# A change to a kernel

A Trainium2 kernel in raw Bass. Each change is traced through the code before it is run; then its result is given, and at the end why.

## The inputs

From the reference program:

~~~python
D_MODEL = 1024
BATCH = 1
SEQ = 512
DEPTH = 2
N_MIXERS = 2
N_GDN_LAYERS = (DEPTH + 1) // 2
N_DIFF_LAYERS = DEPTH // 2
GDN_HEADS = 8
GDN_DK = 128
GDN_DV = 128
GDN_QK = GDN_HEADS * GDN_DK
GDN_V = GDN_HEADS * GDN_DV
GDN_CONV = 4
GDN_CHUNK = 64
GDN_IN = 2 * GDN_QK + 2 * GDN_V + 2 * GDN_HEADS
DIFF_HEADS = 8
DIFF_HD = D_MODEL // (2 * DIFF_HEADS)
DIFF_IN = 3 * D_MODEL
DIFF_Q_BLOCK = 128
ROPE_THETA = 10000.0
FFN_HIDDEN = 2816
FFN_CONV = 3
DEEPNORM_ALPHA = (2.0 * DEPTH) ** 0.25
DEEPNORM_BETA = (8.0 * DEPTH) ** -0.25
LN_EPS = 1e-5
RMS_EPS = 1e-6
kernel_name = "hybrid_gdn_diffattn_convffn_deepnorm"
_drawn_inputs = setup_inputs
def setup_inputs(seed: int = 0) -> dict:
    key = jax.random.key(seed)
    ks = jax.random.split(key, 24)
    f32 = jnp.float32
    nrm = lambda k, shape, s: jax.random.normal(k, shape, f32) * s
    x = jax.random.normal(ks[0], (BATCH, SEQ, D_MODEL), f32)
    offset = jax.random.randint(ks[1], (BATCH, 1), 0, 4096, dtype=jnp.int32)
    positions = offset + jnp.arange(SEQ, dtype=jnp.int32)[None, :]
    ng, nd = N_GDN_LAYERS, N_DIFF_LAYERS
    conv_ch = 2 * GDN_QK + GDN_V
    dt = jnp.exp(jax.random.uniform(ks[2], (ng, GDN_HEADS), f32, math.log(1e-3), math.log(1e-1)))
    return {
        "x": x,
        "positions": positions,
        "gdn_w_in": nrm(ks[3], (ng, D_MODEL, GDN_IN), D_MODEL ** -0.5),
        "gdn_conv_w": nrm(ks[4], (ng, GDN_CONV, conv_ch), GDN_CONV ** -0.5),
        "gdn_a_log": jnp.log(jax.random.uniform(ks[5], (ng, GDN_HEADS), f32, 1.0, 16.0)),
        "gdn_dt_bias": dt + jnp.log(-jnp.expm1(-dt)),
        "gdn_norm_w": 1.0 + nrm(ks[6], (ng, GDN_DV), 0.02),
        "gdn_w_out": nrm(ks[7], (ng, GDN_V, D_MODEL), GDN_V ** -0.5 * DEEPNORM_BETA),
        "diff_w_in": nrm(ks[8], (nd, D_MODEL, DIFF_IN), D_MODEL ** -0.5),
        "diff_lam_q1": nrm(ks[9], (nd, DIFF_HD), 0.1),
        "diff_lam_k1": nrm(ks[10], (nd, DIFF_HD), 0.1),
        "diff_lam_q2": nrm(ks[11], (nd, DIFF_HD), 0.1),
        "diff_lam_k2": nrm(ks[12], (nd, DIFF_HD), 0.1),
        "diff_subln_w": 1.0 + nrm(ks[13], (nd, 2 * DIFF_HD), 0.02),
        "diff_w_out": nrm(ks[14], (nd, D_MODEL, D_MODEL), D_MODEL ** -0.5 * DEEPNORM_BETA),
        "ffn_w_up": nrm(ks[15], (DEPTH, D_MODEL, 2 * FFN_HIDDEN), D_MODEL ** -0.5),
        "ffn_conv_w": nrm(ks[16], (DEPTH, FFN_CONV, 2 * FFN_HIDDEN), FFN_CONV ** -0.5),
        "ffn_conv_b": nrm(ks[17], (DEPTH, 2 * FFN_HIDDEN), 0.01),
        "ffn_w_down": nrm(ks[18], (DEPTH, FFN_HIDDEN, D_MODEL), FFN_HIDDEN ** -0.5 * DEEPNORM_BETA),
        "ln_mix_g": 1.0 + nrm(ks[19], (DEPTH, D_MODEL), 0.02),
        "ln_mix_b": nrm(ks[20], (DEPTH, D_MODEL), 0.01),
        "ln_ffn_g": 1.0 + nrm(ks[21], (DEPTH, D_MODEL), 0.02),
        "ln_ffn_b": nrm(ks[22], (DEPTH, D_MODEL), 0.01),
    }
def setup_inputs(seed=0):
    import zlib
    import numpy as np
    out = dict(_drawn_inputs(seed))
    spreads = {}
    factors = {'gdn_norm_w': 24.165,
     'diff_lam_q1': 34.724,
     'diff_lam_k1': 50.096,
     'diff_lam_k2': 33.04,
     'diff_subln_w': 24.876,
     'ffn_conv_b': 8.0,
     'ln_mix_b': 3.1,
     'ln_ffn_b': 3.054,
     'diff_lam_q2': 8.0}
    for name, (base, spread) in spreads.items():
        noise = np.random.default_rng([zlib.crc32(name.encode()), seed]).standard_normal(out[name].shape)
        drawn = base * np.exp(spread * noise) if base else spread * noise
        out[name] = __import__('jax').numpy.asarray(drawn.astype(out[name].dtype))
    for name, factor in factors.items():
        out[name] = (out[name] * factor).astype(out[name].dtype)
    return out
~~~

## The kernel

This version passes the check below. Parts that the changes do not touch are left out, as marked.

~~~python
from contextlib import ExitStack
import itertools
import math
import numpy as np
import concourse.bass as bass
from concourse import mybir
F32 = mybir.dt.float32
F32R = mybir.dt.float32r
BF16 = mybir.dt.bfloat16
I32 = mybir.dt.int32
ALU = mybir.AluOpType
ACT = mybir.ActivationFunctionType
AX = mybir.AxisListType
ds = bass.ds
P = 128
T = 512
NT = T // P
D = 1024
KT = D // P
HEADS = 8
PAIRS = HEADS // 2
HD = 64
FFN = 2816
JT = FFN // P
DEPTH = 2
ALPHA = (2.0 * DEPTH) ** 0.25
LN_EPS = 1e-5
# ... lines 28 to 34 stand in the diff
WS = 4
LEVELS = [2, 4, 8, 16, 32, 64]
GDN_AHEAD = HEADS - 1
ATT_AHEAD = HEADS - 2
ATT_FILL = [(1, 0, 0), (3, 0, 1), (6, 0, 2), (8, 0, 3), (10, 1, 0), (11, 1, 1), (12, 1, 2), (13, 1, 3), (14, 0, 4),
            (14, 1, 4), (15, 0, 5), (15, 1, 5)]
HELD = WS
OUT_BANKS = [[(0, 1), (2, 3), (4, 6), (5, 7)], [(0, 1), (2, 3), (4, 5), (6, 7)], [(0, 1), (4, 5), (6, 7), (2, 3)],
             [(0, 1), (2, 3), (4, 5), (6, 7)]]
TURN_BANKS = [OUT_BANKS[1], OUT_BANKS[0], OUT_BANKS[1], OUT_BANKS[2]]
UP_BANKS = [(0, 1, 2, 3), (0, 1, 4, 5)]
POOL_TB = 2
C_GDN_IN = 0
C_GDN_OUT = C_GDN_IN + 4 * HEADS
# ... lines 49 to 61 left out
def numbered(keys):
    return {k: i + 1 for i, k in enumerate(keys)}, len(keys)
LV = [f"{k}{s}" for s in LEVELS for k in ("P", "T", "TT") if (k, s) != ("T", LEVELS[-1])]
PE_AT, PE_N = numbered(["kk", "qk", "kt", "lt", "vt"] + LV
                       + ["v0", "w", "S0", "v1", "S1", "v2", "S2", "v3", "o", "ms"])
DVE_AT, DVE_N = numbered(["L", "T0a", "T0", "A", "Rw", "kd", "Rv"] + LV + ["S0", "S1", "S2", "o1", "og", "hi", "lo"])
# ... lines 68 to 83 left out
def build(nc, a):
    ctx = ExitStack()
    with ctx:
        def sb(name, shape, dt=F32):
            return ctx.enter_context(nc.sbuf_tensor(name, shape, dt))
        def sem(name):
            return ctx.enter_context(nc.semaphore(name))
# ... lines 91 to 98 left out
        u_hi = sb("u_hi", [P, JT, T], F32R)
        u_lo = sb("u_lo", [P, JT, T], F32R)
# ... lines 101 to 104 left out
        ident = sb("ident", [P, P])
        upto = sb("upto", [P, P])
        after = sb("after", [P, P])
# ... lines 108 to 110 left out
        mean_h = sb("mean_h", [P, P])
# ... lines 112 to 130 left out
        std = sb("std", [P, NT])
# ... lines 132 to 135 left out
        def place(region, slot, name, shape, dt=F32):
            return nc.alloc_sbuf_tensor_at(name, shape, dt, offset=free_at[region] + slot * slot_bytes)
# ... lines 138 to 142 left out
        from_mid = place("uh0", 5, "from_mid", [P, P])
        gcol_t = place("uh0", 7, "gcol_t", [P, P])
        ang, turns = place("y", 4, "ang", [P, T]), place("y", 5, "turns", [P, T])
        pos_i = place("y", 6, "pos_i", [P, T], I32)
        lamp = place("y", 7, "lamp", [P, 2, HD])
        acc_a = place("y", 0, "acc_a", [P, 2, T])
        acc_b = place("y", 2, "acc_b", [P, 2, T])
        qT, kT, vT, gT = ([place("y", 4 * e + i, f"{n}T{e}", [P, T]) for e in BOTH] for i, n in enumerate("qkvg"))
        sq_q = place("uh", 13, "sq_q", [P, T])
        sq_k = place("ul", 13, "sq_k", [P, T])
        sq_qk = [sq_q, sq_k]
        def pair(name, slot, shape=(P, NT, P)):
            return [place("uh", slot, f"{name}0", list(shape)), place("ul", slot, f"{name}1", list(shape))]
        PB, ROW, KD, ER, DT, DD, LT, TM, TT, RW, RV, QD = (pair(n, i) for i, n in enumerate(
            ["PB", "ROW", "KD", "ER", "DT", "DD", "LT", "TM", "TT", "RW", "RV", "QD"]))
        WN, AT, LM = ROW, DT, DD
        S_V = pair("SV", 12, (P, 2, P))
        v_tok = place("y", 0, "v_tok", [P, NT, D])
        qk_raw = [place("uh", i, f"qk_raw{i}", [P, T]) for i in range(2)]
        rope1 = [place("uh", 2 + i, f"rope1{i}", [P, T]) for i in range(2)]
        rope2 = [place("uh", 4 + i, f"rope2{i}", [P, T]) for i in range(2)]
        qr = place("uh", 6, "qr", [P, T])
        kr = place("uh", 8, "kr", [P, T])
        vh = place("uh", 9, "vh", [P, NT, P])
        Eb = [[place("ul", 2 * i + c, f"Eb{i}{c}", [P, T]) for c in range(2)] for i in range(2)]
# ... lines 168 to 174 stand in the diff
        gdn_lo = [place("uh", 4 * i + 2, f"gdn_lo{i}", [P, SLOT], F32R) for i in range(3)] + [
            place("y", 2, "gdn_lo3", [P, SLOT], F32R)]
        att_hi = [place("y", 0, "att_hi0", [P, SLOT], F32R), place("y", 4, "att_hi1", [P, SLOT], F32R),
                  place("uh", 0, "att_hi2", [P, SLOT], F32R), place("uh", 4, "att_hi3", [P, SLOT], F32R)]
        att_lo = [place("y", 2, "att_lo0", [P, SLOT], F32R), place("y", 6, "att_lo1", [P, SLOT], F32R),
                  place("uh", 2, "att_lo2", [P, SLOT], F32R), place("uh", 11, "att_lo3", [P, SLOT], F32R)]
        def chunk_at(c):
            for base, hi, lo in ((C_GDN_OUT, gdn_hi, gdn_lo), (C_ATT_OUT, att_hi, att_lo)):
                if base + WS <= c < base + HEADS:
                    return hi[c - base - WS], lo[c - base - WS]
            return w_hi[:, c % WS, :], w_lo[:, c % WS, :]
        bank = [ctx.enter_context(nc.psum_tensor(f"bank{i}", [P, T], F32)) for i in range(8)]
        def X(e, i):
            return bank[2 + 3 * e + i]
        raw_loaded = [sem(f"raw_loaded{i}") for i in range(RAW)]
        hi_ready, lo_ready, chunk_done = sem("hi_ready"), sem("lo_ready"), sem("chunk_done")
        bank_read = [sem("bank_read0"), sem("bank_read1")]
        x_loaded = [sem(f"x_loaded{i}") for i in range(NT)]
        params_loaded, rope_loaded, stored = sem("params_loaded"), sem("rope_loaded"), sem("stored")
        wab_loaded, wab_zero, gb_loaded = sem("wab_loaded"), sem("wab_zero"), sem("gb_loaded")
        rows_stored, row_loaded = sem("rows_stored"), sem("row_loaded")
        masks_ready, eps_ready = sem("masks_ready"), sem("eps_ready")
        turned = sem("turned")
        x_split = sem("x_split")
        x_hi_ready = sem("x_hi_ready")
        vec_turned, vec_ready = sem("vec_turned"), sem("vec_ready")
        ab_psum, ab_dve, ab_act = sem("ab_psum"), sem("ab_dve"), sem("ab_act")
        rope_dve, rope_act = sem("rope_dve"), sem("rope_act")
        lam_dve, lam_act = sem("lam_dve"), sem("lam_act")
        in_act, in_dve, in_sums = sem("in_act"), sem("in_dve"), sem("in_sums")
        d_pe, d_dve, d_act, d_pool = sem("d_pe"), sem("d_dve"), sem("d_act"), sem("d_pool")
        tb_done, ln_act, ln_dve, ln_pool = sem("tb_done"), sem("ln_act"), sem("ln_dve"), sem("ln_pool")
        f_act, f_dve = sem("f_act"), sem("f_dve")
        v_psum, v_out = sem("v_psum"), sem("v_out")
# ... lines 209 to 215 stand in the diff
            eng.wait_ge(bank_read[r % 2], half_t + 2)
        def wait_done(eng, stage, tb, half):
            kind, count = DONE[stage, tb, half]
            eng.wait_ge(tb_done if kind == "half" else chunk_done, count)
        def fcw(l, j, t):
            return vec[:, l, ds(j * 2 * JT + t, 1)] if j < 2 else vec[:, 2, ds(l * 2 * JT + t, 1)]
        def fcb(l, t):
            return vec[:, 3, ds(l * 2 * JT + t, 1)]
        def gcw(j, t):
            return vec[:, 4, ds(j * 24 + t, 1)]
# ... lines 226 to 228 left out
        att_w = small[:, 5:6]
        bias_rms = eps[:, 0:1]
        bias_ln = eps[:, 1:2]
        bias_rms_small = eps[:, 2:3]
# ... lines 233 to 235 left out
        def tile_of(w, col):
            return w[:, ds(col, P)].rearrange("(k p) n -> p k n", p=P)
        def split_hi(act, base, it, r):
# ... lines 239 to 242 left out
            nc.scalar.activation(w_hi[:, s, :], raw[:, (base + r) % RAW, :], ACT.Copy).then_inc(hi_ready, 1)
        def split_lo(dve, base, it, r):
            s = (base + r) % WS
            dve.wait_ge(hi_ready, base + WS * it + r + 1)
            nc.vector.tensor_tensor(w_lo[:, s, :], raw[:, (base + r) % RAW, :], w_hi[:, s, :].bitcast(F32),
                                    ALU.subtract).then_inc(lo_ready, 1)
        def hold_hi(act, c, free):
            act.wait_ge(raw_loaded[c % RAW], 16 * (c // RAW + 1))
            act.wait_ge(*free)
            nc.scalar.activation(chunk_at(c)[0][:, :], raw[:, c % RAW, :], ACT.Copy).then_inc(hi_ready, 1)
        def hold_lo(dve, c):
            dve.wait_ge(hi_ready, c + 1)
            hi, lo = chunk_at(c)
            nc.vector.tensor_tensor(lo[:, :], raw[:, c % RAW, :], hi[:, :].bitcast(F32),
                                    ALU.subtract).then_inc(lo_ready, 1)
# ... lines 258 to 373 left out
        def _(pool):
            m = [0]
            def made(ins):
                m[0] += 1
                ins.then_inc(masks_ready, 1)
# ... lines 379 to 421 left out
            with pool.Fori(0, PAIRS) as it:
                for e in BOTH:
# ... lines 424 to 428 left out
                    pool.wait_ge(in_dve, 1 + ID_N * h + ID["q norm"])
                    nc.gpsimd.tensor_tensor(QD[e][:, :, :], qT[e][:, :].rearrange("p (n t) -> p n t", n=NT),
                                            ER[e][:, :, :], ALU.mult).then_inc(d_pool, 1)
                    pool.wait_ge(d_dve, D_DVE0 + h * DVE_N + DVE_AT["A"])
                    nc.gpsimd.tensor_tensor(AT[e][:, :, :], AT[e][:, :, :], rep(upto[:, :]),
                                            ALU.mult).then_inc(d_pool, 1)
                    pool.wait_ge(d_act, from_act + ACT_AT["LT"])
                    nc.gpsimd.tensor_tensor(TT[e][:, :, :], LT[e][:, :, :], rep(level1T[:, :]),
                                            ALU.mult).then_inc(d_pool, 1)
# ... lines 438 to 470 left out
        def _(act):
            def hi(j, tb):
# ... lines 473 to 485 left out
            nc.scalar.activation(wab_hi[:, :, 0:2 * HEADS], w_ab[:, :, :], ACT.Copy).then_inc(wab_act, 1)
# ... lines 487 to 492 left out
            nc.scalar.activation(abT[0:2 * HEADS, :], bank[2][0:2 * HEADS, :], ACT.Copy).then_inc(abT_act, 1)
# ... lines 494 to 500 left out
            nc.scalar.activation(z, z, ACT.Exp, scale=-1.0).then_inc(ab_act, 1)
            nc.scalar.activation(ab[:, 1, :, HEADS:], b_in, ACT.Exp, scale=-1.0).then_inc(ab_act, 1)
            act.wait_ge(ab_act, 1)
            nc.scalar.activation(z, z, ACT.Ln, bias=ones[:, 0:1]).then_inc(ab_act, 1)
            nc.scalar.activation(heads_row[:, 0, :], heads_row[:, 0, :], ACT.Exp).then_inc(ab_act, 1)
            act.wait_ge(ab_dve, 5)
            nc.scalar.activation(b_in, ab[:, 1, :, HEADS:], ACT.Ln).then_inc(ab_act, 1)
            act.wait_ge(ab_psum, 6)
            nc.scalar.activation(bege[:, :, :], bank[2][:, 64:96].rearrange("p (n h) -> p n h", n=NT),
                                 ACT.Exp).then_inc(ab_act, 1)
            nc.scalar.activation(kdecs[:, :, :], bank[2][:, 96:128].rearrange("p (n h) -> p n h", n=NT),
                                 ACT.Exp).then_inc(ab_act, 1)
            act.wait_ge(lam_dve, 2)
            nc.scalar.activation(small[:, 2:4], small[:, 0:2], ACT.Exp).then_inc(lam_act, 1)
            def tap(h, r):
                act.wait_ge(chunk_done, 4 * h + r + 1)
                act.wait_ge(in_act, 1 + IA_N * h + (IA["q silu"] if r == 3 else 0))
                nc.scalar.activation(scr[:, r % 2, :], bank[r % 2][:, :], ACT.Copy,
                                     scale=gcw(3, (r - 1) * 8 + h)).then_inc(in_act, 1)
            def silu(h, e, r):
# ... lines 521 to 523 left out
                if r < 3:
                    act.wait_ge(in_act, 1 + IA_N * h + IA["qk"[r - 1] + " silu"])
                    nc.scalar.activation(sq_qk[r - 1][:, :], dst[:, :], ACT.Square).then_inc(in_act, 1)
            def norm_ln(h, e, i):
                act.wait_ge(in_sums, 2 * h + i + 1)
                nc.scalar.activation(sq_qk[i][:, :], X(e, i)[:, :], ACT.Ln, bias=bias_rms).then_inc(in_act, 1)
            def norm_exp(h, i):
                act.wait_ge(in_act, 1 + IA_N * h + IA["qk"[i] + " ln"])
                nc.scalar.activation(sq_qk[i][:, :], sq_qk[i][:, :], ACT.Exp, scale=-0.5).then_inc(in_act, 1)
            def step(h, e, more):
# ... lines 534 to 539 left out
                for dst, col, sign, key in ((DD, neg_col, 1.0, "DDr"), (DT, gcol, -1.0, "DTr")):
                    for n in range(NT):
                        ins = nc.scalar.activation(dst[e][:, n, :], ROW[e][:, n, :], ACT.Relu,
                                                   bias=col[:, n, ds(h, 1)], scale=sign)
                    ins.then_inc(d_act, 1)
                for dst, key in ((DD, "DDr"), (DT, "DTr")):
                    act.wait_ge(d_act, 1 + h * ACT_N + ACT_AT[key])
                    nc.scalar.activation(dst[e][:, :, :], dst[e][:, :, :], ACT.Exp, scale=-1.0).then_inc(d_act, 1)
                for n in range(NT):
                    ins = nc.scalar.activation(ER[e][:, n, :], ROW[e][:, n, :], ACT.Exp, bias=gmid[:, n, ds(h, 1)])
                ins.then_inc(d_act, 1)
                silu(h, e, 3)
                pe("lt")
                nc.scalar.activation(LT[e][:, :, :], v3(X(e, 0)), ACT.Copy).then_inc(d_act, 1)
# ... lines 554 to 566 left out
                nc.scalar.activation(S_V[e][:, 1, :], X(e, 1)[:, 0:P], ACT.Copy).then_inc(d_act, 1)
                pe("w")
                nc.scalar.activation(WN[e][:, :, :], v3(X(e, 0)), ACT.Copy, scale=-1.0).then_inc(d_act, 1)
                if more:
                    silu(h + 1, 1 - e, 2)
                for n in range(1, NT):
                    pe(f"v{n}")
                    nc.scalar.activation(S_V[e][:, 1, :], X(e, 1)[:, n * P:(n + 1) * P], ACT.Copy).then_inc(d_act, 1)
# ... lines 575 to 577 left out
                nc.scalar.activation(PB[e][:, :, :].rearrange("p n t -> p (n t)"), X(e, 2)[:, :],
                                     ACT.Square).then_inc(d_act, 1)
# ... lines 580 to 584 left out
                nc.scalar.activation(rms, X(e, 0)[:, :], ACT.Ln, bias=bias_rms).then_inc(d_act, 1)
# ... lines 586 to 589 left out
                nc.scalar.activation(rms, rms, ACT.Exp, scale=-0.5).then_inc(d_act, 1)
            split_hi(act, C_GDN_IN, 0, 3)
            act.wait_ge(ab_psum, 7)
            nc.scalar.activation(gcol_t[0:NT * HEADS, :], bank[2][0:NT * HEADS, 192:192 + P], ACT.Copy).then_inc(ab_act, 1)
# ... lines 594 to 610 left out
            def deviation(i, tb):
                act.wait_ge(ln_dve, LN_N * i + LN["mv", tb])
                nc.scalar.activation(std[:, tb:tb + 1], mv[:, tb, 1:2], ACT.Sqrt, bias=bias_ln).then_inc(ln_act, 1)
# ... lines 614 to 632 left out
            def split_up(l, r):
# ... lines 634 to 636 left out
                nc.scalar.activation(w_hi[:, c % WS, :], raw[:, c % RAW, :], ACT.Copy).then_inc(hi_ready, 1)
# ... lines 638 to 655 left out
            def ffn(l):
                def tiles(it):
                    for r in range(4):
# ... lines 659 to 666 left out
                        nc.scalar.activation(acc, b[:, :], ACT.Identity, bias=fcb(l, t),
                                             scale=fcw(l, 2, t)).then_inc(f_act, 1)
# ... lines 669 to 671 left out
                        else:
                            act.wait_ge(f_dve, 1 + 4 * p + 3)
                            nc.scalar.activation(u_hi[:, ds(2 * it + s, 1), :].rearrange("p a t -> p (a t)"), acc,
                                                 ACT.Copy).then_inc(f_act, 1)
# ... lines 676 to 683 left out
            for tb in range(NT):
                for half in range(2):
                    wait_done(act, ST_V, tb, half)
                    nc.scalar.activation(v_tok[:, tb, half * T:(half + 1) * T], bank[2 * tb + half][:, :],
                                         ACT.Copy).then_inc(v_out, 1)
            def take(g, kind):
                act.wait_ge(chunk_done, C_QK + 2 * g + kind + 1)
                if not (isinstance(g, int) and g == 0):
                    act.wait_ge(rope_pool, 2 * g + kind - 1)
                nc.scalar.activation(qk_raw[kind][:, :], bank[kind][:, :], ACT.Copy,
                                     scale=(HD ** -0.5 if kind == 0 else 1.0)).then_inc(bank_read[kind], 1)
            def step(it, r):
                h = 2 * it + r
                more = not (isinstance(h, int) and h == HEADS - 1)
                def exps(qb):
                    W = (qb + 1) * P
                    for c in range(2):
                        act.wait_ge(t_dve, 1 + h * TD_N + TD["max", qb, c])
                        nc.scalar.activation(Eb[qb % 2][c][:, 0:W], bank[4 + 2 * (qb % 2) + c][:, 0:W], ACT.Exp,
                                             bias=att_col[:, qb % 2, 0, c:c + 1],
                                             accum_out=att_col[:, qb % 2, 1, c:c + 1]).then_inc(t_act, 1)
                def turned_p(qb):
# ... lines 706 to 721 stand in the diff
                turned_p(0)
                if not more:
                    split_hi(act, C_QK, it, 2 * r + 5)
                exps(2)
                turned_p(1)
                if not more:
# ... lines 728 to 730 left out
                if more:
                    split_hi(act, C_QK, it, 2 * r + 4)
                    take(h + 1, 0)
                else:
                    hold_hi(act, C_ATT_OUT + 5, (v_head, HEADS))
                turned_p(3)
# ... lines 737 to 749 stand in the diff
            step(0, 0)
            with act.Fori(0, PAIRS - 1) as it:
# ... lines 752 to 757 stand in the diff
        @block.vector
        def _(dve):
            nc.vector.memset(eps[:, 0:1], RMS_EPS)
            nc.vector.memset(eps[:, 2:3], RMS_EPS * SMALL * SMALL)
            nc.vector.memset(small[:, :], 0.0)
# ... lines 763 to 767 left out
            def lo(j, tb):
                for half in range(2):
                    dve.wait_ge(x_hi_ready, stage_x(j, tb, half))
                    nc.vector.tensor_tensor(tokens(x_lo, tb, half), turned_bank(j, tb, half),
                                            tokens(x_hi, tb, half).bitcast(F32), ALU.subtract).then_inc(x_split, 1)
            lo(0, 0)
            lo(0, 1)
            split_lo(dve, 0, 0, 0)
            lo(0, 2)
            lo(0, 3)
            split_lo(dve, 0, 0, 1)
            dve.wait_ge(wab_act, 1)
            nc.vector.tensor_tensor(wab_lo[:, :, 0:2 * HEADS], w_ab[:, :, :], wab_hi[:, :, 0:2 * HEADS].bitcast(F32),
                                    ALU.subtract).then_inc(wab_dve, 1)
# ... lines 782 to 784 left out
            nc.vector.tensor_scalar(ang[:, :], ang[:, :], inv_f[:, 0:1], None, ALU.mult).then_inc(rope_dve, 1)
            def table(t, shift, k):
                dve.wait_ge(rope_dve, k)
                nc.vector.tensor_scalar(turns[:, :], ang[:, :], 1.0 / TWO_PI, shift, ALU.mult, ALU.add).then_inc(rope_dve, 1)
                dve.wait_ge(rope_dve, k + 1)
                nc.vector.tensor_scalar(turns[:, :], turns[:, :], ROUND, ROUND, ALU.add, ALU.subtract).then_inc(rope_dve, 1)
# ... lines 791 to 815 left out
            nc.vector.scalar_tensor_tensor(z, a_in, -1.0, a_in, ALU.mult, ALU.max).then_inc(ab_dve, 1)
# ... lines 817 to 821 left out
            nc.vector.reciprocal(beta[:, :, :], ab[:, 1, :, HEADS:]).then_inc(ab_dve, 1)
# ... lines 823 to 825 left out
            nc.vector.scalar_tensor_tensor(gdec[:, :, :], a_in, -1.0,
                                           heads_row[:, 0, :].unsqueeze(1).to_broadcast([P, NT, HEADS]),
                                           ALU.mult, ALU.mult).then_inc(ab_dve, 1)
# ... lines 829 to 832 left out
            nc.vector.tensor_tensor(neg_col[:, :, :], ab[:, 0, :, HEADS:], gcol[:, :, :], ALU.subtract).then_inc(ab_dve, 1)
            dve.wait_ge(ab_act, 7)
            nc.vector.tensor_tensor(bege[:, :, :], bege[:, :, :], beta[:, :, :], ALU.mult).then_inc(ab_dve, 1)
            for i in range(2):
                ins = nc.vector.tensor_tensor(lamp[:, i, :], lamv[:, 2 * i, :], lamv[:, 2 * i + 1, :], ALU.mult)
            ins.then_inc(lam_dve, 1)
# ... lines 839 to 841 left out
            nc.vector.tensor_tensor(small[:, 6:7], small[:, 3:4], small[:, 2:3], ALU.subtract).then_inc(lam_dve, 1)
# ... lines 843 to 845 left out
            nc.vector.tensor_scalar(att_w, att_nw, (1.0 - LAM_INIT) * SMALL, None, ALU.mult).then_inc(lam_dve, 1)
            def tap(h, r, j):
# ... lines 848 to 853 left out
                ins = nc.vector.scalar_tensor_tensor(acc[:, sh:T], bank[r % 2][:, 0:T - sh], gcw(3 - sh, i * 8 + h),
                                                     acc[:, sh:T], ALU.mult, ALU.add)
                ins.then_inc(in_dve if j < 2 else bank_read[r % 2], 1)
            def norms(h, e):
                for i, name in enumerate("qk"):
                    dve.wait_ge(in_act, 1 + IA_N * h + IA[name + " exp"])
                    x = (qT, kT)[i][e]
                    nc.vector.scalar_tensor_tensor(x[:, :], sq_qk[i][:, :], P ** -0.5 if i == 0 else 1.0, x[:, :],
                                                   ALU.mult, ALU.mult).then_inc(in_dve, 1)
            def step(h, e, more):
# ... lines 864 to 875 left out
                def masked(i):
                    pe(f"P{LEVELS[i]}")
                    nc.vector.tensor_tensor(PB[e][:, :, :], v3(X(e, 0)), rep(level[:, i + 1, :]),
                                            ALU.mult).then_inc(d_dve, 1)
# ... lines 880 to 890 left out
                nc.vector.tensor_tensor(LM[e][:, :, :], v3(X(e, 0)), DD[e][:, :, :], ALU.mult).then_inc(d_dve, 1)
                own("L")
                nc.vector.tensor_tensor(TM[e][:, :, :], LM[e][:, :, :], rep(level[:, 0, :]), ALU.mult).then_inc(d_dve, 1)
                own("T0a")
                nc.vector.tensor_tensor(TM[e][:, :, :], TM[e][:, :, :], rep(ident[:, :]), ALU.add).then_inc(d_dve, 1)
                pe("qk")
                act("DT")
                nc.vector.tensor_tensor(AT[e][:, :, :], v3(X(e, 1)), DT[e][:, :, :], ALU.mult).then_inc(d_dve, 1)
                pe("kt")
                nc.vector.tensor_tensor(RW[e][:, :, :], v3(X(e, 2)), bc(bege), ALU.mult).then_inc(d_dve, 1)
                nc.vector.tensor_tensor(KD[e][:, :, :], v3(X(e, 2)), bc(kdecs), ALU.mult).then_inc(d_dve, 1)
                pe("vt")
                nc.vector.tensor_tensor(RV[e][:, :, :], v3(X(e, 1)), bc(beta), ALU.mult).then_inc(d_dve, 1)
# ... lines 904 to 953 left out
                out, slot = TM[e][:, :, :].rearrange("p n t -> p (n t)"), ds(h, 1)
                u = u_hi[:, slot, :].rearrange("p a t -> p (a t)")
                dve.wait_ge(d_act, 1 + h * ACT_N + ACT_AT["rms"])
                nc.vector.tensor_tensor(TM[e][:, :, :], v3(X(e, 2)), LT[e][:, :, :], ALU.mult).then_inc(d_dve, 1)
                own("o1")
                nc.vector.scalar_tensor_tensor(out, out, gdn_nw, gT[e][:, :], ALU.mult, ALU.mult).then_inc(d_dve, 1)
# ... lines 960 to 962 left out
                nc.vector.tensor_tensor(u_lo[:, slot, :].rearrange("p a t -> p (a t)"), out, u.bitcast(F32),
                                        ALU.subtract).then_inc(d_dve, 1)
# ... lines 965 to 994 left out
            def scaled(i, tb):
                y, mean, rstd = x_tok[:, tb, :], mv[:, tb, 0:1], std[:, tb:tb + 1]
                if tb >= POOL_TB:
                    if tb == POOL_TB:
                        dve.wait_ge(gb_loaded, 32 * (i + 1))
                    nc.vector.scalar_tensor_tensor(y, y, mean, gb[:, 0, :], ALU.subtract, ALU.mult).then_inc(ln_dve, 1)
                dve.wait_ge(ln_act, NT * i + tb + 1)
                nc.vector.reciprocal(rstd, rstd).then_inc(ln_dve, 1)
                dve.wait_ge(ln_dve, LN_N * i + LN["inv", tb])
                if tb < POOL_TB:
                    nc.vector.tensor_scalar(y, y, mean, rstd, ALU.subtract, ALU.mult).then_inc(ln_dve, 1)
# ... lines 1006 to 1053 left out
            def ffn(l):
                def tiles(it):
                    for r in range(4):
# ... lines 1057 to 1065 left out
                        nc.vector.scalar_tensor_tensor(acc[:, 1:T], b[:, 0:T - 1], fcw(l, 1, t),
                                                       acc[:, 1:T], ALU.mult, ALU.add).then_inc(f_dve, 1)
# ... lines 1068 to 1071 left out
                        if not gate:
                            wait_read(dve, 1, T_UP[l] // 2 + 2 * it + s)
                            nc.vector.tensor_tensor(acc, acc_a[:, s, :], acc, ALU.mult).then_inc(f_dve, 1)
                            dve.wait_ge(f_act, 1 + 4 * p + 4)
                            slot = ds(2 * it + s, 1)
                            nc.vector.tensor_tensor(u_lo[:, slot, :].rearrange("p a t -> p (a t)"), acc,
                                                    u_hi[:, slot, :].rearrange("p a t -> p (a t)").bitcast(F32),
                                                    ALU.subtract).then_inc(f_dve, 1)
# ... lines 1080 to 1088 left out
            def rope(g, kind):
                name = "qk"[kind]
                last = R_DVE0 + RD_N * g
                dve.wait_ge(rot_pe, 2 * g + kind + 1)
                nc.vector.tensor_tensor(rope2[kind][:, :], bank[4 + kind][:, :], sin[:, :], ALU.mult).then_inc(rope_head, 1)
                dve.wait_ge(rope_head, last + RD["rope2 " + name])
                dve.wait_ge(rope_pool, 2 * g + kind + 1)
                dst = (qr, kr)[kind]
# ... lines 1097 to 1118 stand in the diff
                more = not (isinstance(h, int) and h == HEADS - 1)
                def own(*key):
                    dve.wait_ge(t_dve, 1 + h * TD_N + TD[key])
                def maxima(qb):
                    for c in range(2):
# ... lines 1124 to 1127 left out
                def mix(qb):
# ... lines 1129 to 1131 left out
                    nc.vector.reciprocal(col[:, 2, :], col[:, 1, :]).then_inc(t_dve, 1)
                    own("rec", qb)
                    nc.vector.tensor_scalar(e1, e1, col[:, 2, 1:2], neg_lam, ALU.mult, ALU.mult).then_inc(t_dve, 1)
                    own("e1", qb)
                    nc.vector.scalar_tensor_tensor(Pm[qb % 2][:, 0:W], e0, col[:, 2, 0:1], e1, ALU.mult,
                                                   ALU.add).then_inc(t_dve, 1)
                rope(h, 1)
# ... lines 1139 to 1146 stand in the diff
                mix(1)
# ... lines 1148 to 1155 stand in the diff
                    split_lo(dve, C_QK, it, 2 * r + 4)
                else:
                    hold_lo(dve, C_ATT_OUT + 4)
# ... lines 1159 to 1167 stand in the diff
                nc.vector.tensor_scalar(att_o[:, :], bank[3][:, :], ROOT_MAX, -ROOT_MAX, ALU.min,
                                        ALU.max).then_inc(n_dve, 1)
                if not more:
                    hold_lo(dve, C_ATT_OUT + 6)
            rope(0, 0)
            step(0, 0)
            with dve.Fori(0, PAIRS - 1) as it:
# ... lines 1175 to 1183 stand in the diff
            down(1)
        @block.tensor
        def _(pe):
            def turn(j, tb):
                for half in range(2):
                    for q in range(4):
                        k = 4 * half + q
                        ins = nc.tensor.transpose(bank[TURN_BANKS[j][tb][half]][:, q * P:(q + 1) * P],
                                                  x_tok[:, tb, k * P:(k + 1) * P], ident[:, :])
                    ins.then_inc(turned, 1)
# ... lines 1194 to 1203 left out
            def unit(i, tb, k, c, K, hi, lo, held, done):
                pe.wait_ge(lo_ready, c + 1)
                tok, (high, low) = slice(tb * P, (tb + 1) * P), chunk_at(c)
                for half in range(2):
# ... lines 1208 to 1210 left out
                    ins = nc.tensor.matmul(out, lo[:, k, tok], high[:, cols], start=False, stop=(k == K - 1))
                    if held and half == 1:
                        ins.then_inc(chunk_done, 1)
                    elif done:
                        ins.then_inc(tb_done, 1)
            def block_products(b, s, k, last, cols=slice(0, T)):
                hi, lo = (w[:, s, k * P:(k + 1) * P] for w in (w_hi, w_lo))
# ... lines 1218 to 1220 left out
                ins = nc.tensor.matmul(out, lo, x_hi[:, k, cols], start=False, stop=last)
                if last and cols.stop == T:
                    ins.then_inc(chunk_done, 1)
# ... lines 1224 to 1230 left out
            def square_sum(h, e, i):
                pe.wait_ge(in_act, 1 + IA_N * h + IA["qk"[i] + " sq"])
# ... lines 1233 to 1235 left out
            def step(h, e, more):
# ... lines 1237 to 1242 left out
                def fill(p0, p1):
                    if more:
                        project(h + 1, p0, p1)
                    else:
                        for q in range(p0 * 2 * GDN_AHEAD // (4 * KT), p1 * 2 * GDN_AHEAD // (4 * KT)):
                            if q == 0:
                                pe.wait_ge(bank_read[0], T_UP[0] // 2 + 1)
                                pe.wait_ge(bank_read[1], T_UP[0] // 2 + 1)
                            if q == 1:
                                pe.wait_ge(d_act, 1 + (HEADS - 1) * ACT_N)
                                pe.wait_ge(d_dve, D_DVE0 + (HEADS - 1) * DVE_N)
                            if q == 2 * GDN_AHEAD - 2:
                                pe.wait_ge(d_dve, D_DVE0 + h * DVE_N)
                            mixer_unit(0, q % 2, q // 2)
                def four(i, lhsT, rhs, turn=False):
                    for n in range(NT):
                        out = X(e, i)[:, n * P:(n + 1) * P]
                        if turn:
                            ins = nc.tensor.transpose(out, lhsT(n), ident[:, :])
                        else:
                            ins = nc.tensor.matmul(out, lhsT(n), rhs(n), start=True, stop=True)
                    ins.then_inc(d_pe, 1)
                def part(i, lhsT, rhs, s, h):
                    for n in range(NT):
                        c = slice(n * P, (n + 1) * P)
                        ins = nc.tensor.matmul(halves(X(e, i)[:, c], s, h), lhsT[e][:, n, :], halves(rhs[e][:, n, :], s, h),
                                               start=True, stop=True)
                    ins.then_inc(d_pe, 1)
# ... lines 1271 to 1276 left out
                pe.wait_ge(in_dve, 1 + ID_N * h + ID["k norm"])
# ... lines 1278 to 1313 left out
                S, V = S_V[e][:, 0, :], S_V[e][:, 1, :]
                for n in range(NT):
                    c = slice(n * P, (n + 1) * P)
                    ins = nc.tensor.matmul(X(e, 1)[:, c], TT[e][:, n, :], RV[e][:, n, :], start=True, stop=(n == 0))
                    if n > 0:
                        dve(f"S{n - 1}")
                        ins = nc.tensor.matmul(X(e, 1)[:, c], WN[e][:, n, :], S, start=False, stop=True)
                    ins.then_inc(d_pe, 1)
# ... lines 1322 to 1353 left out
            for k in range(KT):
                nc.tensor.matmul(bank[2][:, :], wab_hi[:, k, :], x_hi[:, k, :], start=(k == 0), stop=False)
                nc.tensor.matmul(bank[2][:, :], wab_hi[:, k, :], x_lo[:, k, :], start=False, stop=False)
                ins = nc.tensor.matmul(bank[2][:, :], wab_lo[:, k, :], x_hi[:, k, :], start=False, stop=(k == KT - 1))
            ins.then_inc(ab_psum, 1)
            pe.wait_ge(params_loaded, 16 * N_PARAMS)
            for i in range(5):
                nr = VEC_ROWS[i]
                nc.tensor.transpose(bank[3 + i][:, 0:nr], rows[0:nr, i, :], ident[0:nr, 0:nr]).then_inc(vec_turned, 1)
            pe.wait_ge(abT_act, 1)
            for i in range(NT):
                ins = nc.tensor.transpose(bank[2][:, 16 * i:16 * i + 16], abT[0:16, i * P:(i + 1) * P],
                                          ident[0:16, 0:16])
            ins.then_inc(ab_psum, 1)
# ... lines 1368 to 1377 left out
            nc.tensor.transpose(bank[2][0:NT * HEADS, 192:192 + P], gcol[:, :, :].rearrange("p n h -> p (n h)"),
                                ident[:, :]).then_inc(ab_psum, 1)
# ... lines 1380 to 1467 left out
                    if k == 0:
                        pe.wait_ge(lo_ready, C_QK + 2 * g + kind + 1)
                        pe.wait_ge(bank_read[kind], T_QK // 2 + g + 1)
                    block_products(kind, (C_QK + 2 * odd + kind) % WS, k, k == KT - 1)
            def rotate(g, kind):
# ... lines 1473 to 1481 stand in the diff
                def dve(*key):
                    pe.wait_ge(t_dve, 1 + h * TD_N + TD[key])
                def act(*key):
                    pe.wait_ge(t_act, 1 + h * TA_N + TA[key])
                def fill(p0, p1):
                    if last:
                        for q in range(len(ATT_FILL)):
                            if p0 <= ATT_FILL[q][0] < p1:
                                if q == 0:
                                    pe.wait_ge(bank_read[0], T_UP[1] // 2 + 1)
                                    pe.wait_ge(bank_read[1], T_UP[1] // 2 + 1)
                                if ATT_FILL[q][1:] == (1, 0):
                                    act("exp", 2, 1)
                                mixer_unit(1, *ATT_FILL[q][1:])
                    else:
                        project_qk(h + 1, (r + 1) % 2, p0, p1)
                def scores(qb):
# ... lines 1499 to 1501 left out
                    for c in range(2):
                        half = slice(P // 2 * c, P // 2 * (c + 1))
# ... lines 1504 to 1508 left out
                def turn(qb):
                    dve("Pm", qb)
                    if qb > 0:
                        act("PT", qb - 1)
                    for kb_ in range(qb + 1):
                        c = slice(kb_ * P, (kb_ + 1) * P)
                        ins = nc.tensor.transpose(bank[2][:, c], Pm[qb % 2][:, c], ident[:, :])
                    ins.then_inc(t_pe, 1)
# ... lines 1517 to 1539 stand in the diff
                scores(3)
                values(1)
                fill(8, 10)
                turn(2)
                fill(10, 11)
                values(2)
                fill(11, 13)
# ... lines 1547 to 1549 left out
                fill(13, 15)
                values(3)
                fill(15, 16)
                act("PT", NT - 1)
            pe.wait_ge(v_out, 2)
            project_qk(0, 0, 0, 2 * KT)
            pe.wait_ge(v_out, 2 * NT)
            rotate(0, 0)
            step(0, 0)
            with pe.Fori(0, PAIRS - 1) as it:
# ... lines 1560 to 1566 stand in the diff
            for k in (HEADS - 2, HEADS - 1):
                pe.wait_ge(n_dve, ND_N * (k + 1))
                for tb in range(3):
                    mixer_unit(1, tb, k)
            mixer_rest(1)
            ffn_start(1)
            ffn(1)
            down(1)
TA, TA_N = numbered([("exp", 0, 0), ("exp", 0, 1), ("exp", 1, 0), ("exp", 1, 1), ("PT", 0), ("exp", 2, 0), ("exp", 2, 1),
                     ("PT", 1), ("exp", 3, 0), ("exp", 3, 1), ("PT", 2), ("PT", 3)])
def mixed(qb):
    return [("rec", qb), ("e1", qb), ("Pm", qb)]
def highest(qb):
    return [("max", qb, c) for c in range(2)]
TD, TD_N = numbered([*highest(0), *highest(1), *mixed(0), *mixed(1), *highest(2), *highest(3), *mixed(2), *mixed(3)])
# ... lines 1582 to 1588 stand in the diff
N_PARAMS = DEPTH * 4 + 2 + 4 + 2 + 4
N_MASKS = 2 + 1 + 2 + 2 + 4 + 1 + 1 + 3 * 7 + 2 + 2 + 2 + 3
AB_DVE = 12
def finished():
    last = [C_GDN_OUT + HEADS - 1, C_DOWN[0] + JT - 1, C_V + KT - 1, C_ATT_OUT + HEADS - 1, C_DOWN[1] + JT - 1]
# ... lines 1594 to 1603 left out
LN, LN_N = numbered([(key, tb, *rest) for tb in range(NT) for key, *rest in
                     [("z", 0), ("z", 1), ("bn", 0), ("bn", 1), ("mv",)]
                     + ([("inv",), ("n",)] if tb < POOL_TB else [("c",), ("inv",), ("y", 0), ("y", 1)])])
LP, LP_N = numbered([(key, tb) for tb in range(POOL_TB) for key in ("g", "b")])
# ... lines 1608 to 1625 left out
~~~

## The check

Each version is built for the chip and then run in the instruction-level simulator with its race detector on. The run must end, and the outputs must be finite and agree with the reference within bounds. A version can fail by a data race, a semaphore race, a deadlock, NaN or inf, wrong values, a read of memory that it has not written, or a refusal by the build. The simulator fills memory that was never written with NaN and refuses most reads of bytes that still belong to an earlier tile.

## Change 1, to the kernel above

~~~diff
--- before.py
+++ after.py
@@ -28,7 +28,7 @@
 RMS_EPS = 1e-6
 F32_MAX = float(np.finfo(np.float32).max)
 ROOT_MAX = 1.8446e19
-SMALL = 2.0 ** -32
+SMALL = 2.0 ** -8
 LAM_INIT = 0.8 - 0.6 * math.exp(-0.3)
 SLOT = 1024
 RAW = 2
@@ -168,7 +168,7 @@
         Pm = [place("ul", 4 + i, f"Pm{i}", [P, T]) for i in range(2)]
         PTs = [place("ul", 6 + i, f"PTs{i}", [P, T]) for i in range(2)]
         att_sq = place("ul", 8, "att_sq", [P, T])
-        att_std = place("ul", 9, "att_std", [P, T])
+        att_rms = place("ul", 9, "att_rms", [P, 2, NT])
         att_o = place("ul", 10, "att_o", [P, T])
         att_col = place("ul", 11, "att_col", [P, 2, 3, 2])
         gdn_hi = [place("uh", 4 * i, f"gdn_hi{i}", [P, SLOT], F32R) for i in range(3)] + [place("y", 0, "gdn_hi3", [P, SLOT], F32R)]
@@ -209,7 +209,7 @@
         wab_act, wab_dve, abT_act = sem("wab_act"), sem("wab_dve"), sem("abT_act")
         t_pe, t_dve, t_act, v_head = sem("t_pe"), sem("t_dve"), sem("t_act"), sem("v_head")
         rot_pe, rope_pool, rope_head = sem("rot_pe"), sem("rope_pool"), sem("rope_head")
-        n_sq, n_sum, n_std, n_dve = sem("n_sq"), sem("n_sum"), sem("n_std"), sem("n_dve")
+        n_pe, n_act, n_dve = sem("n_pe"), sem("n_act"), sem("n_dve")
         def halves(x, s, h):
             return x.rearrange("p (b h j) -> p b h j", h=2, j=s)[:, :, h, :]
         def wait_read(eng, r, half_t):
@@ -706,16 +706,10 @@
                     W = (qb + 1) * P
                     act.wait_ge(t_pe, 1 + h * TP_N + TP["turn", qb])
                     nc.scalar.activation(PTs[qb % 2][:, 0:W], bank[2][:, 0:W], ACT.Copy).then_inc(t_act, 1)
-                def norm(g):
-                    act.wait_ge(n_sum, g + 1)
-                    nc.scalar.activation(att_std[:, :], bank[2][:, :], ACT.Ln, bias=bias_rms_small,
-                                         scale=SMALL * SMALL).then_inc(n_std, 1)
-                    act.wait_ge(n_std, 2 * g + 1)
-                    nc.scalar.activation(att_std[:, :], att_std[:, :], ACT.Exp, scale=-0.5).then_inc(n_std, 1)
-                if not (isinstance(h, int) and h == 0):
-                    norm(h - 1)
                 exps(0)
                 exps(1)
+                if not (isinstance(h, int) and h == 0):
+                    out_hi(h - 1)
                 split_hi(act, C_QK, it, 2 * r + 3)
                 if not more:
                     split_hi(act, C_QK, it, 2 * r + 4)
@@ -737,13 +731,21 @@
                 if not more:
                     hold_hi(act, C_ATT_OUT + 6, (rope_head, R_DVE0 + RD_N * h + RD["kr"]))
                     hold_hi(act, C_ATT_OUT + 7, (rope_head, R_DVE0 + RD_N * h + RD["kr"]))
-                act.wait_ge(n_dve, ND_N * h + ND["oc"])
-                nc.scalar.activation(att_sq[:, :], att_o[:, :], ACT.Square).then_inc(n_sq, 1)
                 if more:
                     take(h + 1, 1)
-                if not more:
-                    norm(h)
-            nc.scalar.preload_act_table_set("natural_log_exp_and_others")
+                act.wait_ge(n_dve, ND_N * h + ND["oc"])
+                for qb in range(NT):
+                    c = slice(qb * P, (qb + 1) * P)
+                    ins = nc.scalar.activation(att_sq[:, c], att_o[:, c], ACT.Square, scale=P ** -0.5,
+                                               accum_out=att_rms[:, 0, qb:qb + 1])
+                ins.then_inc(n_act, 1)
+                act.wait_ge(n_act, NA_N * h + NA["sq"])
+                nc.scalar.activation(att_rms[:, 1, :], att_rms[:, 0, :], ACT.Sqrt, bias=bias_rms_small,
+                                     scale=SMALL * SMALL).then_inc(n_act, 1)
+            def out_hi(h):
+                act.wait_ge(n_pe, h + 1)
+                nc.scalar.activation(u_hi[:, ds(h, 1), :].rearrange("p a t -> p (a t)"), bank[3][:, :], ACT.Copy,
+                                     scale=att_w).then_inc(n_act, 1)
             take(0, 0)
             split_hi(act, C_QK, 0, 2)
             take(0, 1)
@@ -752,6 +754,7 @@
                 for r in (1, 2):
                     step(it, r)
             step(0, HEADS - 1)
+            out_hi(HEADS - 1)
             mixer_out(1)
             ffn(1)
             down(1)
@@ -1097,22 +1100,23 @@
                 nc.vector.tensor_tensor(dst[:, :], rope1[kind][:, :], rope2[kind][:, :], ALU.add).then_inc(rope_head, 1)
             def n_own(h, name):
                 dve.wait_ge(n_dve, ND_N * h + ND[name])
-            def guarded(h):
-                dve.wait_ge(n_std, 2 * h + 2)
-                nc.vector.scalar_tensor_tensor(att_std[:, :], bank[2][:, :], F32_MAX / P, att_std[:, :], ALU.is_le,
-                                               ALU.mult).then_inc(n_dve, 1)
-            def weighted(h):
-                n_own(h, "rw")
-                nc.vector.scalar_tensor_tensor(att_o[:, :], att_o[:, :], att_w, att_std[:, :], ALU.mult,
-                                               ALU.mult).then_inc(n_dve, 1)
-            def split_out(h):
+            def normed(h):
+                ms, rstd = att_rms[:, 0, :], att_rms[:, 1, :]
+                dve.wait_ge(n_act, NA_N * h + NA["std"])
+                nc.vector.reciprocal(rstd, rstd).then_inc(n_dve, 1)
+                n_own(h, "inv")
+                nc.vector.scalar_tensor_tensor(rstd, ms, F32_MAX / P, rstd, ALU.is_le, ALU.mult).then_inc(n_dve, 1)
+                n_own(h, "flag")
+                for qb in range(NT):
+                    block_o = att_o[:, qb * P:(qb + 1) * P]
+                    ins = nc.vector.tensor_scalar(block_o, block_o, rstd[:, qb:qb + 1], None, ALU.mult)
+                ins.then_inc(n_dve, 1)
+            def out_lo(h):
                 slot = ds(h, 1)
-                u = u_hi[:, slot, :].rearrange("p a t -> p (a t)")
-                n_own(h, "o")
-                nc.vector.tensor_copy(u, att_o[:, :]).then_inc(n_dve, 1)
-                n_own(h, "hi")
-                nc.vector.tensor_tensor(u_lo[:, slot, :].rearrange("p a t -> p (a t)"), att_o[:, :], u.bitcast(F32),
-                                        ALU.subtract).then_inc(n_dve, 1)
+                dve.wait_ge(n_act, NA_N * h + NA["hi"])
+                nc.vector.scalar_tensor_tensor(u_lo[:, slot, :].rearrange("p a t -> p (a t)"), bank[3][:, :], att_w,
+                                               u_hi[:, slot, :].rearrange("p a t -> p (a t)").bitcast(F32),
+                                               ALU.mult, ALU.subtract).then_inc(n_dve, 1)
             def step(it, r):
                 h = 2 * it + r
                 first = isinstance(h, int) and h == 0
@@ -1139,8 +1143,10 @@
                 maxima(0)
                 maxima(1)
                 if not first:
-                    guarded(h - 1)
+                    normed(h - 1)
                 mix(0)
+                if not first:
+                    out_lo(h - 1)
                 split_lo(dve, C_QK, it, 2 * r + 3)
                 if not more:
                     split_lo(dve, C_QK, it, 2 * r + 4)
@@ -1148,8 +1154,6 @@
                 maxima(2)
                 if not more:
                     split_lo(dve, C_QK, it, 2 * r + 5)
-                if not first:
-                    weighted(h - 1)
                 maxima(3)
                 mix(2)
                 if more:
@@ -1159,9 +1163,6 @@
                 mix(3)
                 if not more:
                     hold_lo(dve, C_ATT_OUT + 5)
-                if not first:
-                    split_out(h - 1)
-                    n_own(h - 1, "lo")
                 if more:
                     rope(h + 1, 0)
                 dve.wait_ge(t_pe, 1 + h * TP_N + TP["pv"])
@@ -1175,9 +1176,8 @@
                 for r in (1, 2):
                     step(it, r)
             step(0, HEADS - 1)
-            guarded(HEADS - 1)
-            weighted(HEADS - 1)
-            split_out(HEADS - 1)
+            normed(HEADS - 1)
+            out_lo(HEADS - 1)
             hold_lo(dve, C_ATT_OUT + 7)
             mixer_out(1)
             ffn(1)
@@ -1473,9 +1473,12 @@
                 wait_read(pe, kind, T_QK // 2 + g)
                 nc.tensor.matmul(bank[4 + kind][:, :], swap[:, :], qk_raw[kind][:, :], start=True,
                                  stop=True).then_inc(rot_pe, 1)
-            def mean_square(h):
-                pe.wait_ge(n_sq, h + 1)
-                nc.tensor.matmul(bank[2][:, :], mean_h[:, :], att_sq[:, :], start=True, stop=True).then_inc(n_sum, 1)
+            def turned_out(h):
+                pe.wait_ge(n_dve, ND_N * h + ND["o"])
+                for qb in range(NT):
+                    c = slice(qb * P, (qb + 1) * P)
+                    ins = nc.tensor.transpose(bank[3][:, c], att_o[:, c], ident[:, :])
+                ins.then_inc(n_pe, 1)
             def step(it, r):
                 h = 2 * it + r
                 last = isinstance(h, int) and h == HEADS - 1
@@ -1517,23 +1520,26 @@
                 def values(qb):
                     act("PT", qb)
                     for kb_ in range(qb + 1):
-                        ins = nc.tensor.matmul(bank[3][:, qb * P:(qb + 1) * P], vh[:, kb_, :],
-                                               PTs[qb % 2][:, kb_ * P:(kb_ + 1) * P], start=(kb_ == 0),
-                                               stop=(kb_ == qb))
+                        ins = nc.tensor.matmul(bank[3][:, qb * P:(qb + 1) * P], PTs[qb % 2][:, kb_ * P:(kb_ + 1) * P],
+                                               vh[:, kb_, :], start=(kb_ == 0), stop=(kb_ == qb))
                     if qb == NT - 1:
                         ins.then_inc(t_pe, 1)
+                first = isinstance(h, int) and h == 0
                 fill(0, 1)
-                if not (isinstance(h, int) and h == 0):
-                    mean_square(h - 1)
                 rotate(h, 1)
                 fill(1, 3)
                 pe.wait_ge(rope_head, R_DVE0 + RD_N * h + RD["kr"])
                 scores(0)
                 scores(1)
-                fill(3, 6)
+                fill(3, 5)
+                if not first:
+                    turned_out(h - 1)
+                fill(5, 6)
                 turn(0)
                 scores(2)
                 pe.wait_ge(v_head, h + 1)
+                if not first:
+                    pe.wait_ge(n_dve, ND_N * (h - 1) + ND["lo"])
                 values(0)
                 fill(6, 8)
                 turn(1)
@@ -1560,7 +1566,7 @@
                 for r in (1, 2):
                     step(it, r)
             step(0, HEADS - 1)
-            mean_square(HEADS - 1)
+            turned_out(HEADS - 1)
             pe.wait_ge(t_act, 1 + (HEADS - 1) * TA_N + TA["exp", 3, 1])
             for k in range(ATT_AHEAD):
                 mixer_unit(1, 2, k)
@@ -1582,7 +1588,8 @@
 TP, TP_N = numbered([("sc", 0, 0), ("sc", 0, 1), ("sc", 1, 0), ("sc", 1, 1), ("turn", 0), ("sc", 2, 0), ("sc", 2, 1),
                      ("turn", 1), ("sc", 3, 0), ("sc", 3, 1), ("turn", 2), ("turn", 3), "pv"])
 RD, RD_N = numbered(["rope2 q", "qr", "rope2 k", "kr"])
-ND, ND_N = numbered(["oc", "rw", "o", "hi", "lo"])
+ND, ND_N = numbered(["oc", "inv", "flag", "o", "lo"])
+NA, NA_N = numbered(["sq", "std", "hi"])
 D_DVE0 = 1 + DVE_N
 R_DVE0 = 1 + RD_N
 VEC_ROWS = [90, 88, 88, 88, 96]
~~~

### Trace

1. Hunks in order.
- `SMALL` becomes 2^-8. It feeds `eps[:, 2:3]` and `att_w`.
- `att_std` [P,T] at ul 9 becomes `att_rms` [P,2,NT].
- Semaphores `n_sq`, `n_sum`, `n_std` become `n_pe`, `n_act`.
- ScalarE: `norm` is removed and `out_hi(h-1)` is added after `exps(1)`, ahead of `split_hi(... 2*r+3)`. Four Squares with `accum_out` and a Sqrt close the step. The table preload goes.
- VectorE: `normed` and `out_lo` replace `guarded`, `weighted`, `split_out`. `out_lo(h-1)` sits after `mix(0)`, ahead of `split_lo(... 2*r+3)`.
- TensorE: `turned_out` replaces `mean_square`. `values` swaps its operands. `fill(3,6)` is cut into `fill(3,5)`, `turned_out(h-1)`, `fill(5,6)`. A wait on `n_dve` "lo" is added before `values(0)`.
- Tables: `ND` is [oc, inv, flag, o, lo], `NA` is [sq, std, hi].

2. Layout. `matmul(bank[3][:, qb block], PTs[...], vh[:, kb_, :])` computes `lhsT.T @ rhs` = P[q,k] @ v, so each 128-column block holds tokens by features. The mean over features is now a free-axis sum per block, which is what `accum_out` into `att_rms[:, 0, qb]` gives. `transpose(bank[3][:, c], att_o[:, c], ident)` restores features by tokens, where `att_w` is a per-partition scalar. The layout is consistent.

3. Scale and overflow. Sqrt(2^-16·ms + 2^-16·eps), then a reciprocal, gives 2^8/rms, and `att_w` carries 2^-8. Clamped values square to at most 3.40255e38; divided by 128 and summed over 128 they stay below 3.4028e38. The `is_le` flag at `F32_MAX / P` multiplies a finite reciprocal by 0 or 1. No inf appears here.

4. Counts on `n_act`. ScalarE order is sq(0)=1, std(0)=2, hi(0)=3, sq(1)=4, and so on, matching `NA_N * h + NA[...]`. `n_dve`: oc(0)=1, inv=2, flag=3, o=4, lo=5, oc(1)=6. Each semaphore has one incrementing engine, so no wait can be met by a foreign increment.

5. Bank 3. Is it overwritten while still being read? `turned_out(h-1)` waits for "o", which follows "oc" on VectorE, the last reader of the `values` output. ScalarE reads after `n_pe`, VectorE after `NA["hi"]`, and `values(0)` waits for "lo". The readers and writers are chained. After the last head, `pe.wait_ge(n_dve, ND_N * (k + 1))` with k = 7 needs 40 = lo(7) before `mixer_rest(1)`.

6. `att_rms` reuse. Squares of head h+1 wait for oc(h+1), which is issued after o(h) and lo(h) have been counted in the same semaphore. VectorE's first read of `att_rms` follows "std", so both rows are written.

7. The removed `mean_square` also made TensorE wait on `n_sq`, and through it on lo(h-2). For mixer units with k up to 5 in the last step, the new wait in step 6, 5·5+5 = 30, covers lo(5). That ordering survives.

8. Middle step, h = 3: can the three engines block one another? TensorE reaches `turned_out(2)` after `fill(3,5)`. That fill is `project_qk(4, ...)` on kind 0, whose `lo_ready` wait stands at k == 0, in `fill(0,1)`, for chunk C_QK+8. That chunk was split in step 2 by `2 * r + 4`. VectorE needs std(2), given at the end of ScalarE's step 2. ScalarE's `out_hi(2)` waits for `n_pe` 3, which TensorE gives without needing step 3's own `split_hi`. Kind 1 (chunk C_QK+9) is first needed in `fill(8,10)`, after `turned_out`. The middle step runs.

9. Last step, h = 7 (`step(0, 7)`, so it = 0, r = 7). Here `fill` runs `ATT_FILL` entries instead. `fill(0,1)` has none; `fill(1,3)` takes (1,0,0), a unit on chunk C_ATT_OUT+0; `fill(3,5)` takes (3,0,1), that is `mixer_unit(1, 0, 1)`, token block 0, k = 1, on chunk C_ATT_OUT+1. Its body is `unit`, which opens with `pe.wait_ge(lo_ready, c + 1)`.

10. Who supplies that chunk? Query and key chunks are C_QK..C_QK+15 (two per head), and the last step's splits 2r+3, 2r+4, 2r+5 = 17, 18, 19 precede the held chunks C_ATT_OUT+4 and up, so C_ATT_OUT = C_QK+16. The constants' own lines are left out, but these indices fix the value. Step 6 (it = 2, r = 2) splits 4·2+7 = 15 and 4·2+8 = 16. So chunk 17 = C_ATT_OUT+1 is split only in step 7 by `split_lo(dve, C_QK, it, 2 * r + 3)`.

11. Where does that split now stand? On VectorE: `normed(6)`, `mix(0)`, `out_lo(6)`, then the split. `out_lo(6)` waits for `n_act` 3·6+3 = 21, the "hi" of head 6. On ScalarE: `exps(0)`, `exps(1)`, `out_hi(6)`, then `split_hi` of 17. `out_hi(6)` waits for `n_pe` 7. `n_pe` 7 comes from `turned_out(6)` on TensorE, which is issued after `fill(3,5)`.

12. The cycle: TensorE in `fill(3,5)` waits for `lo_ready` C_ATT_OUT+2. VectorE cannot reach that split because `out_lo(6)` waits for ScalarE's hi(6). ScalarE cannot reach it because `out_hi(6)` waits for `turned_out(6)`, which sits behind the blocked TensorE wait. Could any earlier increment satisfy `lo_ready`? Each chunk adds 1 in order from VectorE only, and 16 is the highest index split so far, so the count is one short. In the passing version, `guarded` and `norm` depended only on `mean_square`, issued after `fill(0,1)`, so the split at 17 could go ahead.

13. Remaining places: after the loop, `turned_out(7)`, `out_hi(7)` and `normed(7)`/`out_lo(7)` follow hold_hi 6 and 7 and would resolve. The alternation of Exp and Sqrt table sets costs loads, which the Trainium skill's page on ScalarE activation LUTs says the compiler back end inserts before each activation that needs one.

14. Weighing: layout, numerics, bank 3 and semaphore counts close. The three-engine cycle in head 7 depends on no timing and is met on every schedule, before any output is stored. The forecast is a deadlock in the last attention step.

Verdict before the run: it deadlocks (chance of passing: 4 in 100).

### Result

The version deadlocked.

~~~text
DeadlockException: Deadlock detected!
simulate(): machine quiescent with 56 timeline(s) still parked — deadlock:
  core 0 I-2074: parked on SemWait { wait: SyncWait { sync_type: semaphore, id: 158, ant_name: Some("n_pe"), wait_mode: sem_ge_imm, wait_value: Some(7), wait_reg: None }, receive_overhead_ns: 8 }
  core 0 I-4074: parked on SemWait { wait: SyncWait { sync_type: semaphore, id: 159, ant_name: Some("n_act"), wait_mode: sem_ge_imm, wait_value: Some(21), wait_reg: None }, receive_overhead_ns: 7 }
  core 0 I-431: parked on SemWait { wait: SyncWait { sync_type: semaphore, id: 103, ant_name: Some("lo_ready"), wait_mode: sem_ge_imm, wait_value: Some(132), wait_reg: None }, receive_overhead_ns: 0 }
[cut]
~~~

## Trying a fix

Step 12 found it: the wait for `lo_ready` 132 is TensorE's in `fill(3, 5)`, `n_act` 21 is VectorE's in `out_lo(6)`, `n_pe` 7 is ScalarE's in `out_hi(6)`. `turned_out(6)` must precede that fill; it needs only `scores(0)`, `scores(1)` and `normed(6)`.

~~~diff
--- before.py
+++ after.py
@@ -1532,8 +1532,7 @@
                 scores(0)
                 scores(1)
-                fill(3, 5)
                 if not first:
                     turned_out(h - 1)
-                fill(5, 6)
+                fill(3, 6)
                 turn(0)
                 scores(2)
~~~

`turned_out(6)` now waits only for count 34 on `n_dve`, which VectorE reaches before `mix(0)` and without chunk C_ATT_OUT+1. Then `out_hi(6)`, `out_lo(6)` and both halves of the split follow, and the fill can start. No semaphore count or address changes, and bank 3 keeps its waits. The risk is a second fault that the deadlock hid, in head 7's tail or in the values; the counts traced there close. Chance of passing: 88 in 100.

The patched version passed the check.

The run confirms that the ring is gone and that no second fault stood behind it; the patched version was not run on a chip. The patch cures the fault. It gives up `fill(3, 5)` as TensorE work ahead of the wait for "o", in heads 1 to 6 too, where there was no ring. Another place: on ScalarE and VectorE alike, the `2 * r + 3` split ahead of `out_hi` and `out_lo` (not run).

## Why change 1 failed

The rule comes from the code: an engine issues in order, so a wait placed before a split holds back the split as well, and a TensorE unit that needs the split may not stand before the producer of that wait. Before the change, `mean_square(h - 1)` came right after `fill(0, 1)`, so `norm` and `guarded` finished without that chunk. The Trainium skill's page on debugging hangs names unsatisfiable semaphore waits as a cause of hangs, so a chip would hang too (not run).

The trace in hindsight. The forecast was right. Steps 11 and 12 decided it and hold: they name the three waits and the order behind them, and the message bears them out. Read as the wait for chunk C_ATT_OUT+1, its `lo_ready` value gives C_ATT_OUT = 130. Step 10 derived C_ATT_OUT = C_QK+16 although the constants are left out; step 9 took the left-out body of `mixer_unit` to call `unit` on chunk C_ATT_OUT+k. The printed value fits both but does not prove them by itself, since C_QK and that body are not printed. The pass of the patched version supports the closings in steps 2 to 7 and 13, within the simulator. Step 8 speaks of the order before the patch; there the message supports it, because ScalarE stood at `n_pe` 7, in `out_hi(6)`, so it had passed the `out_hi` of heads 0 to 5. No second fault was named.

To carry over. When a change puts a wait ahead of a weight split on one engine, check each filler unit issued before the producer of that wait, above all in the last trip, where the filler uses other chunks.
